# Two-layer network: gated recurrence and attention, window pooling, gated feed-forward

A Trainium2 kernel in Tile, and a series of changes to it. Each change is traced through the code, then its result is given.

The kernel keeps 544 token columns of `x` in SBUF as eight 128-row blocks, and runs a recurrence-and-attention layer, a pooling layer, a feed-forward part after each, and a final norm. TensorE multiplies operands split into a high and a low float32r part, three matmuls per block, into PSUM banks from `psm`, `pacc` and later `pone`; the feed-forward gate and up products use a seven-product block scheme in `strassen`, or `plain` for the first pair of the second layer. ScalarE makes the high parts and the activations, VectorE the low parts and the sums, while `supply` loads and splits weights into the slots listed in `spare`. The counters `beat` and `step` place delayed work in the code order. Tile adds the semaphores and hands out slots, and `manual_schedule` keeps the named engines in code order.

## The inputs

The reference program's inputs, by name, type and shape:

~~~text
x_prompt: float32 [1, 512, 1024]
x_sample: float32 [1, 32, 1024]
cache_sb_k: float32 [1, 1, 512, 8, 64]
cache_sb_v: float32 [1, 1, 512, 8, 64]
state_lru_h: float32 [1, 1, 512]
state_lru_conv: float32 [1, 1, 3, 512]
state_pool: float32 [1, 1, 15, 1024]
hyb_w_in: float32 [1, 1024, 2560]
hyb_conv_w: float32 [1, 4, 512]
hyb_conv_b: float32 [1, 512]
hyb_rg_w: float32 [1, 8, 64, 64]
hyb_rg_b: float32 [1, 512]
hyb_ig_w: float32 [1, 8, 64, 64]
hyb_ig_b: float32 [1, 512]
hyb_lambda: float32 [1, 512]
hyb_w_out: float32 [1, 1024, 1024]
pool_w: float32 [1, 4, 256, 256]
pool_scale: float32 [1, 1024]
norm_mix: float32 [2, 1024]
norm_ffn: float32 [2, 1024]
ffn_gate: float32 [2, 1024, 2816]
ffn_up: float32 [2, 1024, 2816]
ffn_down: float32 [2, 2816, 1024]
norm_final: float32 [1024]
~~~

## The kernel

This version passes the check below. Parts that the changes do not touch are left out, as marked.

~~~python
import math
from contextlib import ExitStack
import concourse.bass as bass
import concourse.tile as tile
from concourse import mybir
from concourse.masks import make_identity
from concourse._compat import with_exitstack
F32 = mybir.dt.float32
F32R = mybir.dt.float32r
AF = mybir.ActivationFunctionType
ALU = mybir.AluOpType
P = 128
NS, NP = 32, 512
T = NS + NP
HN = T // 2
HALVES = ((0, slice(0, HN)), (1, slice(HN, T)))
LAST = (slice(0, NS + 256), slice(NS + 256, T))
D = 1024
KD = D // P
NH, DH = 8, 64
DR = 512
DFF = 2816
EPS = 1e-6
LT = 547
WINDOWS = (2, 4, 8, 16)
# ... lines 26 to 33 left out
):
    nc = tc.nc
    ve, ac, gp, pe = nc.vector, nc.scalar, nc.gpsimd, nc.tensor
    cst = ctx.enter_context(tc.tile_pool(name="cst", bufs=1))
    big = ctx.enter_context(tc.tile_pool(name="big", bufs=1))
    s2 = ctx.enter_context(tc.tile_pool(name="s2", bufs=2))
    psm = ctx.enter_context(tc.tile_pool(name="psm", bufs=2, space=bass.MemoryType.PSUM))
    pguard = tc.tile_pool(name="pacc", bufs=2, space=bass.MemoryType.PSUM, reuse_waits="tile")
    pacc = pguard.__enter__()
    def opened(name, side, bufs=1):
        guard = tc.tile_pool(name=name, bufs=bufs, side=side, reuse_waits="tile")
        return guard, guard.__enter__()
    lg, lp = opened("lp", "left")
    sl = ctx.enter_context(tc.tile_pool(name="sl", bufs=1, side="right"))
# ... lines 48 to 50 left out
    def nm(s):
        uid[0] += 1
        return f"{s}_{uid[0]}"
    def accp():
        return pacc.tile([P, 2, 512], F32, tag="acc", name=nm("acc"))
    def small(t="sm"):
        return psm.tile([P, 512], F32, tag=t, name=nm(t))
    turn = {"sA": 0, "sB": 0}
    def scr(t):
        i = turn[t] % 3 + 3 * (t == "sB")
        turn[t] += 1
        return sl.tile([P, 1024], F32, tag=f"w{i}", name=nm(t))
    rr = lambda ap: ap.bitcast(F32R)
    def half(ap):
        return ap.rearrange("p (a b) -> p a b", a=2)
    nosync = mybir.DependencyInfo(mybir.DependencyClass.NoSync, mybir.DependencyReason.DATA)
    phases = [[], []]
    def phase(table):
        ins = ac.preload_act_table_set(table).ins
        for p in phases[1]:
            tc.add_manual_dep(ins, p.name, nosync, reason="table")
        phases[0], phases[1] = [ins], []
    def act(*a, **k):
        i = ac.activation(*a, **k).ins
        for p in phases[0]:
            tc.add_manual_dep(i, p.name, nosync, reason="table")
        phases[1].append(i)
# ... lines 78 to 85 left out
    gvec = cst.tile([KD, P], F32, name="gvec")
    ac.dma_start(gvec, norm_mix[0].rearrange("(k p) -> k p", p=P))
    ident = cst.tile([P, P], F32, name="ident")
    make_identity(nc, ident)
    ones = cst.tile([P, P], F32, name="ones")
    gp.memset(ones, 1.0)
    eps = cst.tile([P, 1], F32, name="eps")
    gp.memset(eps, EPS)
    vec = cst.tile([96, P], F32, name="vec")
# ... lines 95 to 109 left out
    m01 = cst.tile([P, NS], F32, name="m01")
# ... lines 111 to 114 left out
    mone = cst.tile([P, NS], F32, name="mone")
    gp.tensor_scalar(mone, m01, -1.0, 1.0, op0=ALU.mult, op1=ALU.add)
    cols0 = cst.tile([P, KD], F32, name="cols0")
# ... lines 118 to 120 left out
    cols = cst.tile([P, 96], F32, name="cols")
    col = lambda i: cols[:, i : i + 1] if i >= KD else cols0[:, i : i + 1]
    def load_w(src, nk):
        raw = wp.tile([P, 8, P], F32, tag="raw", name=nm("raw"))
        nc.sync.dma_start(raw[:, :nk], src.rearrange("(k p) m -> p k m", p=P))
        hi = wp.tile([P, 8, P], F32R, tag="whi", name=nm("whi"))
        ac.activation(hi[:, :nk], raw[:, :nk], AF.Copy)
        lo = wp.tile([P, 8, P], F32R, tag="wlo", name=nm("wlo"))
        ve.tensor_tensor(lo[:, :nk], raw[:, :nk], hi[:, :nk].bitcast(F32), op=ALU.subtract)
        return hi, lo
    def mm3(ps, w, wi, xh, xl, first, last, parts):
        wh, wl = w
        seq = [(wh, xh), (wh, xl), (wl, xh)]
        for j, (a, b) in enumerate(seq):
            for h, s in parts:
                pe.matmul(ps[:, h, : s.stop - s.start], lhsT=a[:, wi, :], rhs=b[:, s],
                          start=first and j == 0, stop=last and j == 2)
    def gemm_steps(ps, src, xh, xl, order=None, parts=HALVES):
        n = src.shape[0] // P
        step = 8 if n == 8 else n // 2
        w = [None]
        def one(pos, j, i):
            if j == 0:
                w[0] = load_w(src[pos * P : (pos + step) * P, :], step)
            mm3(ps, w[0], i, xh[pos + i], xl[pos + i], pos + j == 0, pos + j == n - 1, parts)
# ... lines 146 to 150 left out
    x = big.tile([P, KD, T], F32, name="x")
    def finish_rs(ss, parts):
        rt = s2.tile([P, 8], F32, tag="rt", name=nm("rt"), bufs=1)
        for r, c0, c1 in parts:
            act(rt[r, c0:c1], ss[r, c0:c1], AF.Sqrt, bias=eps[r], scale=1.0 / D)
            ve.reciprocal(rt[r, c0:c1], rt[r, c0:c1])
        return rt
    def spread(r, rt, ts):
        pb = small(), small()
        for t, s in enumerate(ts):
            n = s.stop - s.start
            o = pb[0][:, P * t : P * t + n] if t < 4 else pb[1][:, :n]
            pe.transpose(o, rt[:n, t : t + 1].to_broadcast([n, P]), ident[:n, :n])
        ac.activation(r[:, ts[0].start : ts[3].stop], pb[0], AF.Copy)
        ac.activation(r[:, ts[4]], pb[1][:, : ts[4].stop - ts[4].start], AF.Copy)
    class Norm:
        def __init__(self, gcol):
            self.gcol = gcol
            self.xh, self.xl = [], []
            self.acc = s2.tile([P, T + NS], F32, tag="nacc", name=nm("nacc"), bufs=1)[:, :T]
        def square(self, k):
            if k == 0:
                ac.activation(self.acc, x[:, k], AF.Square)
            else:
                t = s2.tile([P, T + NS], F32, tag="nsq", name=nm("nsq"), bufs=1)[:, :T]
                ac.activation(t, x[:, k], AF.Square)
                ve.tensor_add(self.acc, self.acc, t)
        def tiles(self, k):
            return [lp.tile([P, T], F32R, tag=f"x{p}{k}", name=nm("x" + p)) for p in "hl"]
        def split(self, k, f=None):
            g = col(self.gcol + k)
            h, l = self.tiles(k)
            (f or ac.activation)(h, x[:, k], AF.Copy, scale=g)
            ve.scalar_tensor_tensor(l, x[:, k], g, h.bitcast(F32), op0=ALU.mult, op1=ALU.subtract)
            self.xh.append(h)
            self.xl.append(l)
        def add(self, k):
            self.split(k)
            self.square(k)
        def rs_tok(self, parts):
            phase("sqrt_and_others")
            pr = small()
            sl = []
            for r0, c, a in parts:
                o = (slice(r0, r0 + a.shape[1]), c, c + 1)
                pe.matmul(pr[o[0], c : c + 1], lhsT=a, rhs=ones[:, 0:1], start=True, stop=True)
                sl.append(o)
            return finish_rs(pr, [(slice(0, P), 0, 4)] + sl[4:])
        def rs(self):
            r = self.r = s2.tile([P, T], F32, tag="rs", name=nm("rs"), bufs=1)
            ts = [slice(P * t, min(T, P * (t + 1))) for t in range(5)]
            rt = self.rs_tok([(0, t, self.acc[:, s]) for t, s in enumerate(ts)])
            return lambda: spread(r, rt, ts)
    class Norm2(Norm):
        def tiles(self, k):
            b = fb(k, "xs")
            return rr(b[:, :T]), rr(b[:, T:])
    class Forms(Norm):
        names = ("b11", "n1", "n2", "b21", "t3", "t4", "b22")
        def __init__(self, gcol, t0):
            super().__init__(gcol)
            self.f, self.d, self.t0 = {}, {}, t0
        def tmp(self, i):
            b = hp.tile([P, T], F32, tag=f"h{'hl'[i % 2]}{self.t0 + i // 2}", name=nm("tmp"))
            return b[:, :HN], b[:, HN:]
        def form(self, n):
            if n not in self.f:
                i = 2 * self.names.index(n)
                if i == 12:
                    b = fb(12, n)
                    b = b[:, :1088], b[:, 1088:]
                else:
                    b = fb(i, n), fb(i + 1, n)
                self.f[n] = [rr(t).rearrange("p (k c) -> p k c", k=4) for t in b]
            return self.f[n]
        def put(self, n, j, src, scale=None):
            h, l = [t[:, j] for t in self.form(n)]
            if scale is None:
# ... lines 229 to 233 left out
        def add(self, k):
            j, g = k % 4, col(self.gcol + k)
            x0, x1 = x[:, k, :HN], x[:, k, HN:]
            if k < 4:
                if j % 2 == 0:
                    self.d[j], self.d[j + 1] = self.tmp(j // 2)
                d = self.d[j]
                self.put("b11", j, x0, g)
                ve.tensor_tensor(d, x0, x1, op=ALU.subtract)
                self.put("n1", j, d, g)
            else:
                d, g0 = self.d[j], col(self.gcol + j)
                (t, q), (r, _) = self.tmp(2 + 2 * (j % 3)), self.tmp(3 + 2 * (j % 3))
                ac.activation(t, x1, AF.Copy, scale=g)
                ve.scalar_tensor_tensor(q, d, g0, t, op0=ALU.mult, op1=ALU.add)
                self.put("n2", j, q, -1.0)
                self.put("b21", j, x0, g)
                ve.scalar_tensor_tensor(r, x[:, j, HN:], g0, t, op0=ALU.mult, op1=ALU.subtract)
                self.put("t3", j, r, -1.0)
                ve.scalar_tensor_tensor(q, x0, g, q, op0=ALU.mult, op1=ALU.subtract)
                self.put("t4", j, q, -1.0)
                self.put("b22", j, t)
            self.square(k)
    class LateForms(Forms):
# ... lines 258 to 264 left out
        def tmp2(self, i):
            return [hp.tile([P, T], F32R if i > 3 else F32, tag=f"h{p}{i}", name=nm("tmp")) for p in "hl"]
        def add(self, k, at):
            gk, (j, i) = col(self.gcol + k), (k % 4, k % 4 // 2)
            bs = [(x[:, k, s], *self.block(k, h)) for h, s in HALVES]
            for src, h, _ in bs:
                ac.activation(h, src, AF.Copy, scale=gk)
            sq = self.acc if k == 0 else hp.tile([P, T], F32, tag=f"h{'hl'[k % 2]}0", name=nm("nsq"))
            ac.activation(sq, x[:, k], AF.Square)
            def low():
                for src, h, l in bs:
                    ve.scalar_tensor_tensor(l, src, gk, h.bitcast(F32), op0=ALU.mult, op1=ALU.subtract)
                if k:
                    ve.tensor_add(self.acc, self.acc, sq)
            if k == 0:
                two = lambda t: t.rearrange("p (j c) -> p j c", j=2)
                self.d, self.t, self.q = [[two(b) for b in self.tmp2(n)] for n in (2, 1, 3)]
            d, t = self.d[i][:, j % 2], self.t[i][:, j % 2]
            at(1, low)
            if k < 4:
                h, l = [b[:, j] for b in self.form("n1")]
                at(1, lambda: ve.tensor_tensor(d, x[:, k, :HN], x[:, k, HN:], op=ALU.subtract))
                at(2, lambda: ac.activation(h, d, AF.Copy, scale=gk))
                at(3, lambda: ve.scalar_tensor_tensor(l, d, gk, h.bitcast(F32), op0=ALU.mult, op1=ALU.subtract))
            else:
                at(1, lambda: ac.activation(t, x[:, k, HN:], AF.Copy, scale=gk))
        def sum(self, n, i, at):
            g = lambda k: col(self.gcol + k)
            d, t, q = [b[i] for b in (self.d, self.t, self.q)]
            o = d if n == "t3" else q
            h, l = [b[:, 2 * i : 2 * i + 2] for b in self.form(n)]
            def value():
                for j in range(2):
                    k = 2 * i + j
                    if n == "n2":
                        ve.scalar_tensor_tensor(q[:, j], d[:, j], g(k), t[:, j], op0=ALU.mult, op1=ALU.add)
                    elif n == "t3":
                        ve.scalar_tensor_tensor(d[:, j], x[:, k, HN:], g(k), t[:, j], op0=ALU.mult, op1=ALU.subtract)
                    else:
                        ve.scalar_tensor_tensor(q[:, j], x[:, 4 + k, :HN], g(4 + k), q[:, j], op0=ALU.mult, op1=ALU.subtract)
            at(0, value)
            at(1, lambda: ac.activation(h, o, AF.Copy, scale=-1.0))
            at(2, lambda: ve.scalar_tensor_tensor(l, o, -1.0, h.bitcast(F32), op0=ALU.mult, op1=ALU.subtract))
# ... lines 308 to 327 left out
    ss = cst.tile([P, 8], F32, name="ss")
# ... lines 329 to 331 left out
    phase("sqrt_and_others")
    rt = finish_rs(ss, [(slice(0, P), 0, 4), (slice(0, NS), 4, 5)])
    rs = s2.tile([P, T], F32, tag="rs", name="rs0", bufs=1)
    spread(rs, rt, [slice(NS + P * t, NS + P * (t + 1)) for t in range(4)] + [slice(0, NS)])
    rsv = half(rs)
    kcs = [lp.tile([P, 512], F32, tag=f"kc{i}", name=nm("kc")) for i in range(2)]
    bdr, bdi = [t.rearrange("p (c o) -> p c o", c=4) for t in kcs]
    for t, src in ((bdr, rg_w), (bdi, ig_w)):
        gp.memset(t, 0.0)
        wv = src[0].rearrange("(c two) i o -> two i c o", two=2)
        gp.dma_start(t[0:64, :, 0:64], wv[0])
        gp.dma_start(t[64:128, :, 64:128], wv[1])
    sp = cst.tile([P, 4], F32, name="sp")
    lq_ = cst.tile([P, 4], F32, name="lq_")
    ly = cst.tile([P, 4], F32, name="ly")
    ly2 = cst.tile([P, 4], F32, name="ly2")
# ... lines 348 to 362 left out
    spm4 = cst.tile([P, 4], F32, name="spm4")
    ve.tensor_scalar(spm4, sp, -4.0, None, op0=ALU.mult)
    sp2 = cst.tile([P, 4], F32, name="sp2")
    ve.tensor_scalar(sp2, sp, 2.0, None, op0=ALU.mult)
    gb = cst.tile([P, 8], F32, name="gb")
    ve.tensor_scalar(gb, cols[:, 68:76], 0.5, None, op0=ALU.mult)
    stt = cst.tile([P, 4, 8], F32, name="stt")
    H, lru = [], []
    for c in range(4):
        ps = accp()
        gemm(ps, W0[:, 1536 + P * c : 1536 + P * (c + 1)], n0.xh, n0.xl)
        U = scr("sA")
# ... lines 375 to 379 left out
        Y = scr("sB")
# ... lines 381 to 386 left out
        tr = hp.tile([P, 548], F32, tag=f"hh{4 + c}", name=nm("tr"))
        ti = hp.tile([P, 548], F32, tag=f"hl{c}", name=nm("ti"))
# ... lines 389 to 394 left out
        a = hp.tile([P, 548], F32, tag=f"hh{c}", name=nm("a"))
        act(a[:, :LT], tr[:, :LT], AF.Exp, bias=spm4[:, c : c + 1], scale=spm4[:, c : c + 1])
        act(tr[:, :LT], tr[:, :LT], AF.Tanh, bias=sp2[:, c : c + 1], scale=sp2[:, c : c + 1])
        lru.append((a, tr, ti))
    phase("sqrt_and_others")
    for c in range(4):
        a, tr, ti = lru[c]
        act(tr[:, :LT], tr[:, :LT], AF.Sqrt, scale=0.25)
        ve.scalar_tensor_tensor(tr[:, :LT], a[:, :LT], 1.0, tr[:, :LT], op0=ALU.add, op1=ALU.mult)
        gp.tensor_mul(ti[:, :LT], ti[:, :LT], tr[:, :LT])
        h = hp.tile([P, T], F32, tag=f"hl{4 + c}", name=nm("H"))
        ve.tensor_tensor_scan(h[:, 0:NS], a[:, 0:NS], ti[:, 0:NS], col(80 + c), op0=ALU.mult, op1=ALU.add)
        ve.tensor_tensor_scan(h[:, NS:], a[:, 35:LT], ti[:, 35:LT], 0.0, op0=ALU.mult, op1=ALU.add)
        gp.tensor_copy(stt[:, c, 0:1], h[:, T - 1 : T])
        gp.tensor_copy(stt[:, c, 1:2], h[:, NS - 1 : NS])
        H.append(h)
    phase("sigmoid_and_others")
    def states_out():
# ... lines 413 to 415 left out
        sto = s2.tile([P, 512], F32, tag="wt", name="sto")
# ... lines 417 to 425 left out
    vc = [lp.tile([P, 512], F32, tag=f"vc{t}", name=nm("vc")) for t in range(4)]
# ... lines 427 to 429 left out
    def cached_k(p):
        pk = small()
        for t in range(4):
            o = 512 * (t % 2) + P * p
            pe.transpose(pk[:, P * t : P * (t + 1)], kraw[t // 2][:, o : o + P], ident)
        kc = lp.tile([P, 512], F32, tag=f"kc{p}", name=nm("kc"))
        ac.activation(kc, pk, AF.Copy)
        kcT.append(kc)
    mh = [hp.tile([P, T], F32R, tag=f"hh{p}", name=nm("mh")) for p in range(4)]
    ml = [hp.tile([P, T], F32R, tag=f"hl{p}", name=nm("ml")) for p in range(4)]
    vtm = lp.tile([P, 2048], F32, tag="vtm", name="vtm").rearrange("p (t c) -> p t c", t=4)
    vsm = lp.tile([NS, 512], F32, tag="vsm", name="vsm")
    qT, kT = [], []
# ... lines 443 to 447 left out
    def unit_z(p, i):
        N = P * (i + 1)
# ... lines 450 to 467 left out
    def unit_t(p, i, r):
        N = P * (i + 1)
# ... lines 470 to 472 left out
        wt = s2.tile([P, 512], F32, tag="wt", name=nm("wt"))
# ... lines 474 to 485 left out
    def k_tok(p):
# ... lines 487 to 489 left out
        ko = big.tile([P, 512], F32, tag="ko", name=nm("ko"))
        ac.activation(ko, pk, AF.Copy)
        nc.sync.dma_start(k_p[0, 0].rearrange("(t p) h d -> p t (h d)", p=P)[:, :, P * p : P * (p + 1)],
                          ko.rearrange("p (t c) -> p t c", t=4))
    def k_smp(p):
        pk = small()
        pe.transpose(pk[:NS, :P], kT[p][:, 0:NS], ident)
        ks = big.tile([P, 512], F32, tag="ko", name=nm("ks"))
        ac.activation(ks[:NS, :P], pk[:NS, :P], AF.Copy)
        nc.sync.dma_start(k_s[0, 0].rearrange("t h d -> t (h d)")[:, P * p : P * (p + 1)], ks[:NS, :P])
    def v_tok(p):
        pk = small()
        for t in range(4):
            pe.transpose(pk[:, P * t : P * (t + 1)], vT[p][:, NS + P * t : NS + P * (t + 1)], ident)
        ac.activation(vtm[:, :, P * p : P * (p + 1)], pk.rearrange("p (t c) -> p t c", t=4), AF.Copy)
    def v_smp(p):
        pk = small()
        pe.transpose(pk[:NS, :P], vT[p][:, 0:NS], ident)
        ac.activation(vsm[:, P * p : P * (p + 1)], pk[:NS, :P], AF.Copy)
    vT = []
    parts = {}
    def split_in(name, p, t):
        i = 4 if name == "q" else 6
        h = hp.tile([P, 512], F32R, tag=f"hh{i}", name=nm(name + "h"))
        l = hp.tile([P, 512], F32R, tag=f"hh{i + 1}", name=nm(name + "l"))
        ac.activation(h, t[:, NS:T], AF.Copy)
        ve.tensor_tensor(l, t[:, NS:T], h.bitcast(F32), op=ALU.subtract)
        parts[name, p] = h, l
    def qkv(p):
        pq, pk, pv = accp, accp, accp
        def q_out(ps):
            q = hp.tile([P, T], F32, tag=f"hh{8 + p}", name=nm("q"))
            ve.scalar_tensor_tensor(half(q[:, :T]), ps[:, :, :HN], DH ** -0.5, rsv, op0=ALU.mult, op1=ALU.mult)
            qT.append(q)
            split_in("q", p, q)
        def k_out(ps):
            k = hp.tile([P, T], F32, tag=f"hl{8 + p}", name=nm("k"))
            ve.tensor_mul(half(k[:, :T]), ps[:, :, :HN], rsv)
            kT.append(k)
            split_in("k", p, k)
        def v_out(ps):
            v = s2.tile([P, T], F32, tag=("nacc", "nsq")[p % 2], name=nm("v"), bufs=1)
            ve.tensor_mul(half(v[:, :T]), ps[:, :, :HN], rsv)
            vT.append(v)
        return [f for j, out in enumerate((q_out, k_out, v_out))
                for f in steps(W0[:, 512 * j + P * p : 512 * j + P * (p + 1)], n0.xh, n0.xl, out)]
    def steps(src, xh, xl, out, **k):
        ps = []
        def first(f):
            ps.append(accp())
            fs.extend(gemm_steps(ps[0], src, xh, xl, **k))
        fs = []
        def go(j):
            if j == 0:
                first(None)
            fs[j]()
            if j == KD - 1:
                out(ps[0])
        return [lambda j=j: go(j) for j in range(KD)]
    def v_out():
        nc.sync.dma_start(v_p[0, 0].rearrange("(t p) h d -> p t (h d)", p=P), vtm)
        nc.sync.dma_start(v_s[0, 0].rearrange("t h d -> t (h d)"), vsm)
    at = big.tile([P, P], F32, tag="at", name="at")
    def sample_z(r):
        s = slice(64 * r, 64 * r + 64)
        zp, zq = small("z"), small("z")
        for p in range(4):
            o = slice(32 * p, 32 * p + 32)
            lq = qT[p][s, 0:NS]
            pe.matmul(zp[o, :512], lhsT=lq, rhs=kcT[p][s], start=True, stop=True)
# ... lines 560 to 568 left out
    def sample_t(r, new):
        z = wts["s", r]
        pw = small()
        wt = s2.tile([P, 512], F32, tag="wt", name=nm("wt"))
# ... lines 573 to 591 left out
    def sample_out():
        pt = small()
        pe.transpose(pt[:, :P], at, ident)
        for p in range(4):
            ac.activation(mh[p][:, 0:NS], pt[:, NS * p : NS * (p + 1)], AF.Copy)
        for p in range(4):
            ve.tensor_tensor(ml[p][:, 0:NS], pt[:, NS * p : NS * (p + 1)], mh[p][:, 0:NS].bitcast(F32), op=ALU.subtract)
    def gate(c):
        def out(ps):
            g = hp.tile([P, T], F32, tag=f"hh{4 + c}", name=nm("G"))
            ve.tensor_mul(half(g), ps[:, :, :HN], rsv)
            t = s2.tile([P, T], F32, tag=("nacc", "nsq")[c % 2], name=nm("gt"), bufs=1)
            ac.activation(t, g, AF.Square, scale=0.044715 ** 0.5)
            ve.scalar_tensor_tensor(t, t, 1.0, g, op0=ALU.add, op1=ALU.mult)
            act(t, t, AF.Tanh, scale=(2.0 / math.pi) ** 0.5)
            ve.scalar_tensor_tensor(t, t, 1.0, g, op0=ALU.add, op1=ALU.mult)
            ve.scalar_tensor_tensor(t, t, 0.5, H[c], op0=ALU.mult, op1=ALU.mult)
            h = hp.tile([P, T], F32R, tag=f"hh{4 + c}", name=nm("mh"))
            l = hp.tile([P, T], F32R, tag=f"hl{4 + c}", name=nm("ml"))
            ac.activation(h, t, AF.Copy)
            ve.tensor_tensor(l, t, h.bitcast(F32), op=ALU.subtract)
            mh.append(h)
            ml.append(l)
        return steps(W0[:, 2048 + P * c : 2048 + P * (c + 1)], n0.xh, n0.xl, out)
    def add_x(ps, m):
        ve.tensor_add(half(x[:, m]), half(x[:, m]), ps[:, :, :HN])
    n1 = []
    def mix_out(m):
        def out(ps):
            add_x(ps, m)
            if m > 1:
                n1[0].add(m)
        return steps(w_out[0][:, P * m : P * (m + 1)], mh, ml, out, order=(4, 5, 6, 0, 1, 2, 7, 3))
    main = [f for p in range(4) for f in qkv(p)] + [f for c in range(4) for f in gate(c)]
    main += [f for pair in zip(mix_out(0), mix_out(1)) for f in pair]
    small_ones = [(4 + 2 * p, cached_k, p) for p in range(4)] + [(20, states_out)]
    us = []
    for p in range(4):
        at_k, at_v = 24 * p + 15 + 3, 24 * p + 23 + 3
        small_ones += [(at_k, k_tok, p), (at_k + 2, k_smp, p), (at_v, v_tok, p), (at_v + 3, v_smp, p)]
        us += [(at_k + 1 + 5 * i, at_v + 2, (unit_z, unit_t, unit_o), (p, i)) for i in range(4)]
    us += [(110 + 6 * r, 0, (sample_z, sample_t, sample_o), (r,)) for r in range(2)]
    free = 0
# ... lines 635 to 649 left out
    lp2 = ctx.enter_context(tc.tile_pool(name="lp2", bufs=1, side="left", reuse_waits="tile"))
    def fb(i, n):
        return lp2.tile([P, 2176 if i == 12 else 1088], F32, tag=f"fb{i}", name=nm(n))
    spare, held = list(range(6)), {}
    def slot(n, dt=F32):
        i = spare.pop(0)
        t = (sl if i < 6 else sl2).tile([P, 1024], dt, tag=f"w{i}", name=nm(n))
        held[id(t)] = t, i
        return t
    def give(*ts):
        for t in ts:
            spare.append(held.pop(id(t))[1])
    v = lambda ap: ap.rearrange("p (u k m) -> p u k m", u=2, k=4)
    PAIRS = DFF // P // 2
    class Steps:
        def __init__(self):
            self.now, self.todo = 0, []
        def later(self, n, f):
            self.todo.append((self.now + n, f))
        def tick(self, sup=None):
            self.now += 1
            due = [t for t in self.todo if t[0] <= self.now]
            self.todo = [t for t in self.todo if t[0] > self.now]
            for _, f in due:
                f()
            if sup:
                sup.ahead()
# ... lines 677 to 680 left out
    class Supply:
        def __init__(self, l, plain=False):
            self.l, self.raw, self.w, self.start = l, {}, {}, None
            self.ops = []
# ... lines 685 to 689 left out
            self.ops.sort(key=lambda o: o[0])
        def due(self, fp):
            k = (fp - 1) // 2
            fs = [f for f in (4 * k - 2, 4 * k - 1, 4 * k + 1, 4 * k) if f >= 0]
            return fs if fp else [], (0, 1) if fp == PAIRS else (1 - fp % 2,)
        def rows(self, fp, at):
            fs, hs = self.due(fp)
            for (t0, t1), (f, h) in zip(at, [(f, h) for h in hs for f in fs[::2]]):
# ... lines 698 to 705 left out
        def load(self, at, n, f):
            def go():
                self.raw[n] = slot(f"r{n[0]}")
                f(self.raw[n])
            self.op(at, 1, go)
        def split(self, at, n, *drop):
            def go():
                hi, lo, raw = slot(f"h{n[0]}", F32R), slot(f"l{n[0]}", F32R), self.raw[n]
                ac.activation(hi, raw, AF.Copy)
                ve.tensor_tensor(lo, raw, hi.bitcast(F32), op=ALU.subtract)
                self.w[n] = hi, lo
                give(*[self.raw.pop(d) for d in drop])
            self.op(at, 2, go)
        def blocks(self, at, n, *which):
# ... lines 720 to 728 left out
        def add(self, at, n, a, b, *drop):
            def go():
                t = self.raw[n] = slot(f"r{n[0]}")
                ve.tensor_add(t, self.raw[a], self.raw[b])
                give(*[self.raw.pop(d) for d in drop])
            self.op(at, 1, go)
        def pair(self, fp):
            n = lambda s: (s, fp)
            f0, f1 = 2 * fp, 2 * fp + 1
# ... lines 738 to 751 left out
            self.split(10, n("t4"), n("t4"))
        def plain(self, fp):
            for j, (t0, t1) in enumerate(((-20, -12), (-18, -10), (-9, -5), (-8, -4))):
                n = f"a{j // 2 + 1}{j % 2 + 1}", fp
                self.blocks(t0, n, (2 * fp + j // 2, j % 2))
                self.split(t1, n, n)
        def ahead(self):
            if self.start is None:
                self.start = beat.now
            while self.ops and self.ops[0][0] <= beat.now - self.start and len(spare) >= self.ops[0][1]:
                self.ops.pop(0)[2]()
        def need(self, n):
            while n not in self.w:
                self.ops.pop(0)[2]()
            return self.w[n]
        def done(self, n):
            give(*self.w.pop(n))
    supply = Supply(0)
    supply.need(("t1", 0))
    n1.append(Forms(16, 8))
    n1[0].add(0)
    n1[0].add(1)
    for m in range(2, KD):
        for f in mix_out(m):
            f()
    for guard in (wg, hg, pguard):
        guard.__exit__(None, None, None)
    hp = ctx.enter_context(tc.tile_pool(name="hp2", bufs=1, side="right", reuse_waits="tile"))
    sc = ctx.enter_context(tc.tile_pool(name="sc2", bufs=2, side="right", reuse_waits="tile"))
    sl2 = ctx.enter_context(tc.tile_pool(name="sl2", bufs=1, side="right", reuse_waits="tile"))
    spare += range(6, 17)
    pone = ctx.enter_context(tc.tile_pool(name="pone", bufs=4, space=bass.MemoryType.PSUM, reuse_waits="tile"))
    def one(n):
        return pone.tile([P, 512], F32, tag="one", name=nm(n))
    ORDER = (("a11", "b11"), ("t1", "n1"), ("t2", "n2"), ("t3", "t3"), ("a12", "b21"), ("a22", "t4"), ("t4", "b22"))
    def hidden(n, t, f, hid):
        a, b = [hp.tile([P, T], F32R, tag=f"h{p}{f % 6}", name=nm("h" + p)) for p in "hl"]
        def low():
            ve.tensor_tensor(b, t, a.bitcast(F32), op=ALU.subtract)
            hid[f] = a, b
        beat.later(n, lambda: ac.activation(a, t, AF.Copy))
        beat.later(n + 1, low)
    def plain(sup, nin, hid):
        s, out = [sc.tile([P, 2 * T], F32, tag=t, bufs=1, name=nm(t)).rearrange("p (f c) -> p f c", f=2) for t in "su"]
        acc = {}
        def mm(i, us, k, bank=None):
            for u in us:
                n = f"a{i + 1}{k // 4 + 1}", 0
                wh, wl = [v(w)[:, u, k % 4] for w in sup.need(n)]
                for h in range(2):
                    if k == 0:
                        acc[i, u, h] = bank()[:, :HN]
                    bh, bl = nin.block(k, h)
                    for j, (a, b) in enumerate(((wh, bh), (wh, bl), (wl, bh))):
                        pe.matmul(acc[i, u, h], lhsT=a, rhs=b, start=k == 0 and j == 0, stop=k == KD - 1 and j == 2,
                                  skip_group_check=True)
            if k % 4 == 3 and us[-1]:
                sup.done(n)
        def gate_out(i):
            for h, c in HALVES:
                ve.tensor_mul(s[:, i, c], acc[i, 0, h], nin.r[:, c])
            beat.later(1, lambda: act(s[:, i], s[:, i], AF.Silu))
            beat.later(2, lambda: ve.tensor_mul(s[:, i], s[:, i], nin.r))
        def up_out(i):
            for h, c in HALVES:
                ve.tensor_mul(out[:, i, c], acc[i, 1, h], s[:, i, c])
            hidden(1, out[:, i], i, hid)
        return mm, gate_out, up_out
    def strassen(sup, nin, fp, hid):
        st = {}
        def product(i, u):
            if i == 0 and u == 0:
                st["s"], st["u"] = [sc.tile([P, 2 * T], F32, tag=t, bufs=1, name=nm(t)).rearrange("p (f c) -> p f c", f=2) for t in "su"]
            if i == 0:
                st["abc", u] = [sc.tile([P, HN], F32, tag=t, name=nm(t)) for t in "abc"]
            bank = "XZXXYXZ"[i]
            first = i in (0, 1, 4)
            if first:
                st[bank, u] = (small("z") if bank == "Z" else one("xy"))[:, :HN]
            o = st[bank, u]
            a, b = ORDER[i]
            (wh, wl), (bh, bl) = [v(w) for w in sup.need((a, fp))], nin.form(b)
            beat.tick(sup)
            mms = [m for k in range(4) for m in ((wh[:, u, k], bh[:, k]), (wh[:, u, k], bl[:, k]))]
            mms += [(wl[:, u, k], bh[:, k]) for k in range(4)]
            for n, (lt, r) in enumerate(mms):
                pe.matmul(o, lhsT=lt, rhs=r, start=first and n == 0, stop=n == 11, skip_group_check=True)
            if u:
                sup.done((a, fp))
            pa, pb, pc = st["abc", u]
            s, out = st["s"], st["u" if u else "s"]
            h0, h1 = slice(0, HN), slice(HN, T)
            def gate(j):
                ve.tensor_mul(s[:, j, h1], s[:, j, h1], nin.r[:, h1])
                beat.later(1, lambda: act(s[:, j], s[:, j], AF.Silu))
                beat.later(2 if j else 1, lambda: ve.tensor_mul(s[:, j], s[:, j], nin.r))
            if i == 0:
                ac.activation(pa, o, AF.Copy)
            elif i == 2:
                ac.activation(pb, o, AF.Copy)
            elif i == 3:
                ac.activation(pc, o, AF.Copy)
                Z = st["Z", u]
                beat.later(1, lambda: ve.scalar_tensor_tensor(out[:, 1, h1], Z, -1.0, pc, op0=ALU.mult, op1=ALU.subtract))
            elif i == 4:
                ve.tensor_tensor(out[:, 0, h0], o, pa, op=ALU.add)
                if not u:
                    beat.later(1, lambda: ve.tensor_mul(s[:, 0, h0], s[:, 0, h0], nin.r[:, h0]))
            elif i == 5 and u == 0:
                ve.scalar_tensor_tensor(s[:, 1, h0], o, -1.0, nin.r[:, h0], op0=ALU.mult, op1=ALU.mult)
                gate(1)
            elif i == 5:
                def up():
                    ve.scalar_tensor_tensor(out[:, 1, h0], o, -1.0, s[:, 1, h0], op0=ALU.mult, op1=ALU.mult)
                    ve.tensor_mul(out[:, 1, h1], out[:, 1, h1], s[:, 1, h1])
                beat.later(1, up)
                hidden(2, out[:, 1], 2 * fp + 1, hid)
            elif i == 6 and u == 0:
                ve.tensor_tensor(s[:, 0, h1], o, pb, op=ALU.add)
                gate(0)
            elif i == 6:
                ve.tensor_tensor(out[:, 0, h1], o, pb, op=ALU.add)
                beat.later(1, lambda: ve.tensor_mul(out[:, 0], out[:, 0], s[:, 0]))
                hidden(1, out[:, 0], 2 * fp, hid)
        return [lambda i=i, u=u: product(i, u) for i in range(7) for u in range(2)]
    def ffn(sup, nin, after=None, mid={}, last=None, first=None):
        hid = {} if first is None else first
        def down(fp):
            fs, hs = sup.due(fp)
            def bank(m, hf, s):
                beat.tick(sup)
                while any(f not in hid for f in fs):
                    beat.tick(sup)
                c = slice(P * (m % 4), P * (m % 4 + 1))
                ps = small()[:, :HN]
                for i, f in enumerate(fs):
                    (wh, wl), (a, b) = sup.row(f, m // 4), hid[f]
                    for j, (lt, r) in enumerate(((wh, a), (wh, b), (wl, a))):
                        pe.matmul(ps, lhsT=lt[:, c], rhs=r[:, s], start=i == 0 and j == 0,
                                  stop=i == len(fs) - 1 and j == 2)
                xs = x[:, m, s]
                ve.tensor_add(xs, xs, ps)
                if hf and m % 4 == 3:
                    for f in fs[::2]:
                        sup.done((f // 2, m // 4))
            return [lambda a=(m, hf, s): bank(*a) for h in hs for m in range(4 * h, 4 * h + 4) for hf, s in HALVES] if fs else []
        def last_down():
# ... lines 899 to 917 left out
            for h in range(2):
                for f in fs[::2]:
                    sup.done((f // 2, h))
        for fp in range(PAIRS):
            if fp or first is None:
                prods, sums = strassen(sup, nin, fp, hid), down(fp)
                for n, f in enumerate(prods):
                    if (fp, n) in mid:
                        mid[fp, n]()
                    f()
                    few = len(sup.due(fp)[0]) < 4
                    for _ in range(n > 3 if few else 0 if n < 5 else 3 if n == 5 else 1):
                        if sums:
# ... lines 931 to 937 left out
    BW = HN - NS - P
    NL = 512 - P - 3 * BW
    TS = [(NS, P)] + [(NS + P - 15 + BW * t, P) for t in range(3)] + [(T - NL - 15, NL + 15), (0, NS)]
    bm = hp.tile([P, 4 * BW], F32, name="bm").rearrange("p (g c) -> p g c", g=4)
    bf = hp.tile([P, 512], F32, name="bf").rearrange("p (g c) -> p g c", g=4)
    bl = big.tile([P, 512], F32, tag="ko", name="bl")[:, : 4 * (NL + NS)].rearrange("p (g c) -> p g c", g=4)
# ... lines 944 to 947 left out
    eye = big.tile([P, P], F32, name="eye")[:, :BW]
    eyl = cst.tile([P, NL], F32, name="eyl")[: NL + 15]
    def bands(*gs):
        if 0 in gs:
            gp.memset(eye, 1.0)
# ... lines 953 to 977 left out
    def pool_load():
# ... lines 979 to 982 left out
        pool["hraw"] = s2.tile([P, 512], F32, tag="wt", name="hraw")
        gp.dma_start(pool["hraw"][:120, :P], st_pool[0, 0].rearrange("t (k p) -> (t k) p", p=P))
    hist = big.tile([P, P], F32, tag="at", name="hist")[:, :120].rearrange("p (k t) -> p k t", k=KD)
# ... lines 986 to 1002 left out
    n2 = []
    def after0(m, *_):
        if m == 0:
            n2.append(Norm2(8))
# ... lines 1007 to 1009 left out
        if m >= 4:
# ... lines 1011 to 1015 left out
            ve.tensor_tensor(pwl[g], pw[g], h.bitcast(F32), op=ALU.subtract)
    def scales(n):
        n.out = n.rs()
        phase("silu_and_others")
    ET = mybir.EngineType
    queues = {ET.PE, ET.DVE, ET.Activation, ET.SP}
    with tc.manual_schedule(engines=queues):
        ffn(supply, n1[0], after0, {(0, 3): lambda: scales(n1[0]), (0, 7): lambda: n1[0].out(), **{(2 * g + 2, 4): lambda g=g: bands(g) for g in range(4)},
                                    (PAIRS - 1, 7): pool_load,
                                    (PAIRS - 1, 12): lambda: pool_hist(0)}, lambda: [pool_hist(i) for i in (1, 2)])
    n2 = n2[0]
    pwh = pool["h"]
    pts = [ptb[0][:, 512 * i : 512 * (i + 1)] for i in range(2)]
    na30 = cst.tile([P, 30], F32, name="na30")
    pst = cst.tile([P, KD, 30], F32, name="pst")
# ... lines 1031 to 1050 left out
    def pool_state(hf):
        pq = one("pq")
        for k in range(4):
            pe.transpose(pq[:30, P * k : P * (k + 1)], pst[:, 4 * hf + k, :], ident)
        so = s2.tile([P, 512], F32, tag="wt", name=nm("so"))
        ac.activation(so[:30], pq[:30], AF.Copy, scale=rt[:30, 6:7])
        gp.dma_start(pl_s[0, 0][:, 512 * hf : 512 * (hf + 1)], so[0:15])
        gp.dma_start(pl_p[0, 0][:, 512 * hf : 512 * (hf + 1)], so[15:30])
    n3 = LateForms(16 + 8, 0)
    todo = {}
    def after(n, f):
        todo.setdefault(step[0] + n, []).append(f)
    def due():
        step[0] += 1
        for f in todo.pop(step[0], []):
            f()
# ... lines 1067 to 1086 left out
    with tc.manual_schedule(engines=queues):
# ... lines 1088 to 1091 left out
        def into(t, i):
            banks[t, i] = (small if t == 0 and not i else lambda: small("z") if t < 3 and not i else one("pi"))()
            pool_in(banks[t, i], t, i)
        def mid(*ts):
            for n, (t, i) in enumerate(ts):
                pool_mid(banks[t, i], t, i, n % 2)
        supply.need(("a12", 0))
        for _ in range(2):
            supply.ops.pop(0)[2]()
        for t in range(6):
            into(t, 0)
        rt = n2.rs_tok([(0, j, a2[:, c : c + n]) for j, (c, n) in enumerate(TS)] + [(0, 6, na30)])
        into(0, 1)
        mid(*[(t, 0) for t in (3, 4, 0, 1, 2, 5)])
        supply.need(("a21", 0))
        into(1, 1)
        into(2, 1)
        mid((0, 1), (1, 1))
        supply.need(("a22", 0))
        for m in range(KD):
            pool_out(m)
            if m < 3:
                into(m + 3, 1)
                mid((m + 2, 1))
                if m:
                    pool_state(m - 1)
            else:
                if m == 3:
                    mid((5, 1))
                    first = {}
                    mm, gate_out, up_out = plain(supply, n3, first)
                beat.tick(supply)
                mm(0, (0, 1), m - 3, lambda: one("f0"))
        give(*ptm, *ptb)
        n3.sum("n2", 0, lambda n, f: after(n + 1, f))
        n3.sum("n2", 1, lambda n, f: after(n + 3, f))
        for i, n in enumerate(("t3", "t3", "t4", "t4")):
            n3.sum(n, i % 2, lambda n, f, i=i: after((5, 6, 10, 12)[i] + n, f))
        after(6, lambda: gate_out(0))
        after(9, lambda: gate_out(1))
        after(9, lambda: up_out(0))
        for m in range(11):
            if m == 2:
                scales(n3)
            if m == 4:
                n3.out()
            due()
            beat.tick(supply)
            if m < 3:
                mm(0, (0, 1), 5 + m, lambda: one("f0"))
            else:
                for k in range(2 * m - 6, 2 * m - 4):
                    mm(1, (k // 8,), k % 8, small if k > 7 else lambda: small("z"))
        beat.later(1, lambda: up_out(1))
        for n in sorted(todo):
            for f in todo[n]:
                beat.later(n - step[0], f)
    TT = [(slice(0, NS), y_s[0])] + [(slice(NS + P * t, NS + P * (t + 1)), y_p[0][P * t : P * (t + 1)]) for t in range(4)]
    def final(sup, hid):
# ... lines 1151 to 1153 left out
        fss = cst.tile([P, 16], F32, name="fss")
# ... lines 1155 to 1165 left out
        def add(t, fs, stop):
            s, _ = TT[t]
            n = s.stop - s.start
            for h in range(2):
                for i, f in enumerate(fs):
                    (wh, wl), (a, b) = sup.row(f, h), hid[f]
                    for j, (lt, r) in enumerate(((a, wh), (b, wh), (a, wl))):
                        pe.matmul(fin[t][h][:n], lhsT=lt[:, s], rhs=r, start=False,
                                  stop=stop and i == len(fs) - 1 and j == 2, skip_group_check=True)
        def out(t):
            s, dst = TT[t]
            n = s.stop - s.start
            y = slot("y")
            q = fss[:n, 3 * t : 3 * t + 3]
            for h in range(2):
                ac.activation(y[:n, 512 * h : 512 * (h + 1)], fin[t][h][:n], AF.Square, accum_out=q[:, h : h + 1])
            ve.tensor_add(q[:, 2:3], q[:, 0:1], q[:, 1:2])
            act(q[:, 2:3], q[:, 2:3], AF.Sqrt, bias=eps[:n], scale=1.0 / D)
            ve.reciprocal(q[:, 2:3], q[:, 2:3])
            for h in range(2):
                c = slice(512 * h, 512 * (h + 1))
                ve.scalar_tensor_tensor(y[:n, c], fin[t][h][:n], q[:, 2:3], grow[:n, c], op0=ALU.mult, op1=ALU.mult)
                (ac if h else nc.sync).dma_start(dst[:, c], y[:n, c])
            give(y)
# ... lines 1190 to 1202 left out
_INS = [
# ... lines 1204 to 1207 left out
_OUTS = [
# ... lines 1209 to 1214 left out
def kernel(**inputs):
# ... lines 1216 to 1222 left out
    for name in _INS:
        a = _np.ascontiguousarray(inputs[name])
        arrays[f"in_{name}_dram"] = a
        args.append(nc.dram_tensor(f"in_{name}_dram", a.shape, _mybir.dt.from_np(a.dtype), kind="ExternalInput").ap())
    for i, (shape, dtype) in enumerate(_OUTS):
        dt = _mybir.dt.from_np(_np.dtype(dtype))
        args.append(nc.dram_tensor(f"out_{i}_dram", shape, dt, kind="ExternalOutput").ap())
# ... lines 1230 to 1234 left out
~~~

## The check

Each version is built for the chip and then run in the instruction-level simulator with its race detector on. The run must end, and the outputs must be finite and agree with the reference within bounds. A version can fail by a data race (a PSUM bank conflict among them), a semaphore race, a deadlock, NaN or inf, wrong values, a read of memory that it has not written, or a refusal by the build. The simulator fills memory that was never written with NaN and refuses most reads of bytes that still belong to an earlier tile. Tile gives a tile its slot at its first write; tiles of one tag take their slots in the order in which the code first writes them, while other ready work may be reordered; a deadlock over slots is found when the kernel is built.

## Change 1, to the kernel above

This one passes the check and is taken as given; a later change starts from it.

~~~diff
--- before.py
+++ after.py
@@ -155,8 +155,8 @@
             act(rt[r, c0:c1], ss[r, c0:c1], AF.Sqrt, bias=eps[r], scale=1.0 / D)
             ve.reciprocal(rt[r, c0:c1], rt[r, c0:c1])
         return rt
-    def spread(r, rt, ts):
-        pb = small(), small()
+    def spread(r, rt, ts, bank):
+        pb = bank(), bank()
         for t, s in enumerate(ts):
             n = s.stop - s.start
             o = pb[0][:, P * t : P * t + n] if t < 4 else pb[1][:, :n]
@@ -165,7 +165,7 @@
         ac.activation(r[:, ts[4]], pb[1][:, : ts[4].stop - ts[4].start], AF.Copy)
     class Norm:
         def __init__(self, gcol):
-            self.gcol = gcol
+            self.gcol, self.bank = gcol, small
             self.xh, self.xl = [], []
             self.acc = s2.tile([P, T + NS], F32, tag="nacc", name=nm("nacc"), bufs=1)[:, :T]
         def square(self, k):
@@ -189,7 +189,7 @@
             self.square(k)
         def rs_tok(self, parts):
             phase("sqrt_and_others")
-            pr = small()
+            pr = self.bank()
             sl = []
             for r0, c, a in parts:
                 o = (slice(r0, r0 + a.shape[1]), c, c + 1)
@@ -200,7 +200,7 @@
             r = self.r = s2.tile([P, T], F32, tag="rs", name=nm("rs"), bufs=1)
             ts = [slice(P * t, min(T, P * (t + 1))) for t in range(5)]
             rt = self.rs_tok([(0, t, self.acc[:, s]) for t, s in enumerate(ts)])
-            return lambda: spread(r, rt, ts)
+            return lambda: spread(r, rt, ts, self.bank)
     class Norm2(Norm):
         def tiles(self, k):
             b = fb(k, "xs")
@@ -332,7 +332,7 @@
     phase("sqrt_and_others")
     rt = finish_rs(ss, [(slice(0, P), 0, 4), (slice(0, NS), 4, 5)])
     rs = s2.tile([P, T], F32, tag="rs", name="rs0", bufs=1)
-    spread(rs, rt, [slice(NS + P * t, NS + P * (t + 1)) for t in range(4)] + [slice(0, NS)])
+    spread(rs, rt, [slice(NS + P * t, NS + P * (t + 1)) for t in range(4)] + [slice(0, NS)], small)
     rsv = half(rs)
     kcs = [lp.tile([P, 512], F32, tag=f"kc{i}", name=nm("kc")) for i in range(2)]
     bdr, bdi = [t.rearrange("p (c o) -> p c o", c=4) for t in kcs]
@@ -771,9 +771,23 @@
     n1.append(Forms(16, 8))
     n1[0].add(0)
     n1[0].add(1)
-    for m in range(2, KD):
-        for f in mix_out(m):
-            f()
+    ORDER = (("a11", "b11"), ("t1", "n1"), ("t2", "n2"), ("t3", "t3"), ("a12", "b21"), ("a22", "t4"), ("t4", "b22"))
+    def block_product(sup, nin, fp, i, u, o, first):
+        a, b = ORDER[i]
+        (wh, wl), (bh, bl) = [v(w) for w in sup.need((a, fp))], nin.form(b)
+        mms = [m for k in range(4) for m in ((wh[:, u, k], bh[:, k]), (wh[:, u, k], bl[:, k]))]
+        mms += [(wl[:, u, k], bh[:, k]) for k in range(4)]
+        for n, (lt, r) in enumerate(mms):
+            pe.matmul(o, lhsT=lt, rhs=r, start=first and n == 0, stop=n == 11, skip_group_check=True)
+    early = {}
+    with tc.manual_schedule(engines={mybir.EngineType.PE}):
+        for m in range(2, KD):
+            if m == KD - 1:
+                for i, u in ((0, 0), (0, 1), (1, 0)):
+                    early[i, u] = small("z" if i else "sm")[:, :HN]
+                    block_product(supply, n1[0], 0, i, u, early[i, u], True)
+            for f in mix_out(m):
+                f()
     for guard in (wg, hg, pguard):
         guard.__exit__(None, None, None)
     hp = ctx.enter_context(tc.tile_pool(name="hp2", bufs=1, side="right", reuse_waits="tile"))
@@ -781,9 +795,9 @@
     sl2 = ctx.enter_context(tc.tile_pool(name="sl2", bufs=1, side="right", reuse_waits="tile"))
     spare += range(6, 17)
     pone = ctx.enter_context(tc.tile_pool(name="pone", bufs=4, space=bass.MemoryType.PSUM, reuse_waits="tile"))
+    n1[0].bank = lambda: one("sc")
     def one(n):
         return pone.tile([P, 512], F32, tag="one", name=nm(n))
-    ORDER = (("a11", "b11"), ("t1", "n1"), ("t2", "n2"), ("t3", "t3"), ("a12", "b21"), ("a22", "t4"), ("t4", "b22"))
     def hidden(n, t, f, hid):
         a, b = [hp.tile([P, T], F32R, tag=f"h{p}{f % 6}", name=nm("h" + p)) for p in "hl"]
         def low():
@@ -817,7 +831,7 @@
                 ve.tensor_mul(out[:, i, c], acc[i, 1, h], s[:, i, c])
             hidden(1, out[:, i], i, hid)
         return mm, gate_out, up_out
-    def strassen(sup, nin, fp, hid):
+    def strassen(sup, nin, fp, hid, early):
         st = {}
         def product(i, u):
             if i == 0 and u == 0:
@@ -920,7 +934,7 @@
                     sup.done((f // 2, h))
         for fp in range(PAIRS):
             if fp or first is None:
-                prods, sums = strassen(sup, nin, fp, hid), down(fp)
+                prods, sums = strassen(sup, nin, fp, hid, {} if fp or first is not None else early), down(fp)
                 for n, f in enumerate(prods):
                     if (fp, n) in mid:
                         mid[fp, n]()
@@ -1020,7 +1034,7 @@
     ET = mybir.EngineType
     queues = {ET.PE, ET.DVE, ET.Activation, ET.SP}
     with tc.manual_schedule(engines=queues):
-        ffn(supply, n1[0], after0, {(0, 3): lambda: scales(n1[0]), (0, 7): lambda: n1[0].out(), **{(2 * g + 2, 4): lambda g=g: bands(g) for g in range(4)},
+        ffn(supply, n1[0], after0, {(0, 5): lambda: scales(n1[0]), (0, 8): lambda: n1[0].out(), **{(2 * g + 2, 4): lambda g=g: bands(g) for g in range(4)},
                                     (PAIRS - 1, 7): pool_load,
                                     (PAIRS - 1, 12): lambda: pool_hist(0)}, lambda: [pool_hist(i) for i in (1, 2)])
     n2 = n2[0]
~~~

## Change 2, to the kernel above

~~~diff
--- before.py
+++ after.py
@@ -1137,10 +1137,10 @@
                 n3.out()
             due()
             beat.tick(supply)
-            if m < 3:
-                mm(0, (0, 1), 5 + m, lambda: one("f0"))
+            if m < 4:
+                mm(0, (0, 1), 4 + m, lambda: one("f0"))
             else:
-                for k in range(2 * m - 6, 2 * m - 4):
+                for k in range(2 * m - 8, 2 * m - 6):
                     mm(1, (k // 8,), k % 8, small if k > 7 else lambda: small("z"))
         beat.later(1, lambda: up_out(1))
         for n in sorted(todo):
~~~

The change lets the eleven-step loop call `mm(0, ...)` with `4 + m` in its first four steps and `mm(1, ...)` with `2 * m - 8` and the index after it in the rest. Two things are to be checked: whether each `k` enters `acc[0, u, h]` exactly once across both loops, and whether `acc[1, u, h]` receives every `k` before `gate_out(1)` and `up_out(1)` read it.

In the first loop `mm(0, (0, 1), m - 3, lambda: one("f0"))` runs for `m` 3 to 7, so `acc[0, u, h]` takes `k` 0 to 4. Steps 0 to 3 of the next loop now pass `4 + m`, which is 4, 5, 6 and 7. `start` requires `k == 0`, so the second `k` 4 starts nothing. The Trainium skill, in PSUM — Partial Sum Buffer, states that a matmul without the first flag adds where its bit is set. Block 4 is counted twice.

Steps 4 to 10 use `range(2 * m - 8, 2 * m - 6)`: seven steps of two, indices 0 to 13. Indices 0 to 7 fill `acc[1, 0, h]` by step 7. `after(9, lambda: gate_out(1))` fires at the ninth `due()`, step 8, and reads a whole sum.

Indices 8 to 13 give `acc[1, 1, h]` blocks 0 to 5; blocks 6 and 7 never enter. `up_out(1)` then reads six blocks of eight. Both faults pass through `hid` into `y_p` and `y_s`, the doubled block in `hid[0]` and the missing ones in `hid[1]`.

Verdict: it gives wrong values.

Result: the version gave wrong values.

~~~text
output 0 (1, 512, 1024): relative error 6.536e-02 (under 2e-2 is asked for); farthest at (0, 106, 642): 1.954311490058899 for 1.5399469137191772
output 1 (1, 32, 1024): relative error 6.248e-02 (under 2e-2 is asked for); farthest at (0, 5, 646): 1.7646628618240356 for 1.4395616054534912
output 2 (1, 1, 512, 8, 64): relative error 2.329e-06 (under 2e-2 is asked for); farthest at (0, 0, 311, 7, 43): 4.393826484680176 for 4.393857002258301
output 3 (1, 1, 512, 8, 64): relative error 2.334e-06 (under 2e-2 is asked for); farthest at (0, 0, 311, 4, 15): 3.99123477935791 for 3.9912631511688232
output 4 (1, 1, 512): relative error 2.900e-06 (under 2e-2 is asked for); farthest at (0, 0, 93): -1.8306913375854492 for -1.8306803703308105
[cut]
~~~

## Change 3, to the kernel above

~~~diff
--- before.py
+++ after.py
@@ -1102,7 +1102,7 @@
             into(t, 0)
         rt = n2.rs_tok([(0, j, a2[:, c : c + n]) for j, (c, n) in enumerate(TS)] + [(0, 6, na30)])
         into(0, 1)
-        mid(*[(t, 0) for t in (3, 4, 0, 1, 2, 5)])
+        mid(*[(t, 0) for t in range(6)])
         supply.need(("a21", 0))
         into(1, 1)
         into(2, 1)
@@ -1115,32 +1115,32 @@
                 mid((m + 2, 1))
                 if m:
                     pool_state(m - 1)
+            elif m == 3:
+                mid((5, 1))
+                first = {}
+                mm, gate_out, up_out = plain(supply, n3, first)
             else:
-                if m == 3:
-                    mid((5, 1))
-                    first = {}
-                    mm, gate_out, up_out = plain(supply, n3, first)
                 beat.tick(supply)
-                mm(0, (0, 1), m - 3, lambda: one("f0"))
+                mm(0, (0, 1), m - 4, lambda: one("f0"))
         give(*ptm, *ptb)
         n3.sum("n2", 0, lambda n, f: after(n + 1, f))
         n3.sum("n2", 1, lambda n, f: after(n + 3, f))
         for i, n in enumerate(("t3", "t3", "t4", "t4")):
-            n3.sum(n, i % 2, lambda n, f, i=i: after((5, 6, 10, 12)[i] + n, f))
+            n3.sum(n, i % 2, lambda n, f, i=i: after((5, 6, 11, 13)[i] + n, f))
         after(6, lambda: gate_out(0))
-        after(9, lambda: gate_out(1))
+        after(10, lambda: gate_out(1))
         after(9, lambda: up_out(0))
-        for m in range(11):
+        for m in range(12):
             if m == 2:
                 scales(n3)
             if m == 4:
                 n3.out()
             due()
             beat.tick(supply)
-            if m < 3:
-                mm(0, (0, 1), 5 + m, lambda: one("f0"))
+            if m < 4:
+                mm(0, (0, 1), 4 + m, lambda: one("f0"))
             else:
-                for k in range(2 * m - 6, 2 * m - 4):
+                for k in range(2 * m - 8, 2 * m - 6):
                     mm(1, (k // 8,), k % 8, small if k > 7 else lambda: small("z"))
         beat.later(1, lambda: up_out(1))
         for n in sorted(todo):
~~~

The change starts `mm(0, ...)` one `pool_out` step later, lengthens the following loop to twelve steps with shifted indices, delays `gate_out(1)` and the `t4` sums by one, and reorders six `mid` calls. Two things are to be checked: whether the loops give `acc` each `k` exactly once, and whether `gate_out(1)` at its new step reads `acc[1, 0, h]` only after its last matmul.

Step `m == 3` of the first loop builds `plain` and calls no `mm`; `mm(0, (0, 1), m - 4, lambda: one("f0"))` then runs for `m` 4 to 7, so `k` is 0 to 3. Steps 0 to 3 of the next loop pass `4 + m`, 4 to 7. Steps 4 to 11 use `range(2 * m - 8, 2 * m - 6)`, eight steps of two, indices 0 to 15. `k // 8` sends 0 to 7 to `acc[1, 0, h]` and 8 to 15 to `acc[1, 1, h]`. Every sum gets its eight blocks once, block 0 first with `start`.

`due()` runs before `mm` in each step, so `after(10, lambda: gate_out(1))` fires at step 9. The last indices of `acc[1, 0, h]`, 6 and 7, were issued at step 7. `gate_out(0)` at step 5 follows block 7 at step 3 and `n3.out()` at step 4. `up_out(1)` is queued after the loop. Every `mm` call stands one step later than before, so it reads no block sooner after `pool_out` than it did. The `t4` sums still end three ticks past the loop, 15 less twelve, before product (5, 0).

The six `mid` pairs are unchanged and all precede `into(1, 1)`. Only `t` 3 and 4 exchange `n % 2`; `t` 1, as wide in `TS` as `t` 3, already takes 1, and `t` 4 already takes 0 at `i` 1.

Verdict: it passes the check.

Result: the version passed the check.

## Change 4, on top of change 1

~~~diff
--- before.py
+++ after.py
@@ -841,17 +841,14 @@
             bank = "XZXXYXZ"[i]
             first = i in (0, 1, 4)
             if first:
-                st[bank, u] = (small("z") if bank == "Z" else one("xy"))[:, :HN]
+                st[bank, u] = early.get((i, u)) or (small("z") if bank == "Z" else one("xy"))[:, :HN]
             o = st[bank, u]
-            a, b = ORDER[i]
-            (wh, wl), (bh, bl) = [v(w) for w in sup.need((a, fp))], nin.form(b)
+            sup.need((ORDER[i][0], fp))
             beat.tick(sup)
-            mms = [m for k in range(4) for m in ((wh[:, u, k], bh[:, k]), (wh[:, u, k], bl[:, k]))]
-            mms += [(wl[:, u, k], bh[:, k]) for k in range(4)]
-            for n, (lt, r) in enumerate(mms):
-                pe.matmul(o, lhsT=lt, rhs=r, start=first and n == 0, stop=n == 11, skip_group_check=True)
+            if (i, u) not in early:
+                block_product(sup, nin, fp, i, u, o, first)
             if u:
-                sup.done((a, fp))
+                sup.done((ORDER[i][0], fp))
             pa, pb, pc = st["abc", u]
             s, out = st["s"], st["u" if u else "s"]
             h0, h1 = slice(0, HN), slice(HN, T)
~~~

The change makes `strassen` take its bank from `early` where one exists, skip that product, and call `block_product` for the others. Two things are to be checked: whether the banks in `early` keep their partial sums from the early matmuls until the last read of `st[bank, u]`, and whether the four `one` slots suffice for the Y banks together with the `sc` tiles of `rs_tok` and `spread`.

`psm` has two slots per tag: `early[0, 0]` and `early[0, 1]` hold both `sm` slots, `early[1, 0]` one of two `z` slots. Product 0 carried `start`; products 2, 3 and 5 have `first` false, and the Trainium skill, in PSUM — Partial Sum Buffer, says such matmuls add where the bit is set. X is last read by the work of `i == 5`, Z by that of `i == 6`.

Until then `mix_out` writes `accp` banks, `down(0)` is empty because `due(0)` gives no `fs`, and `rs_tok` and `spread` take `self.bank`, which is `one`. Z for `u` 1 takes the second `z` slot. Each tile fills its own 2 KiB bank and keeps its slot until its last accessor, so the sums survive.

The `one` tiles in code order are `pr` at `(0, 5)`, two of `spread` at `(0, 8)`, and the Y banks at products (4, 0) and (4, 1). That is five for four slots. The fifth reuses the slot of `pr`, whose only readers are the `AF.Sqrt` calls of `finish_rs`, issued inside `rs_tok` and needing nothing issued later.

Verdict: it passes the check.

Result: the version passed the check.

## Change 5, on top of change 3

~~~diff
--- before.py
+++ after.py
@@ -1102,7 +1102,7 @@
             into(t, 0)
         rt = n2.rs_tok([(0, j, a2[:, c : c + n]) for j, (c, n) in enumerate(TS)] + [(0, 6, na30)])
         into(0, 1)
-        mid(*[(t, 0) for t in range(6)])
+        mid(*[(t, 0) for t in (3, 4, 0, 1, 2, 5)])
         supply.need(("a21", 0))
         into(1, 1)
         into(2, 1)
@@ -1126,11 +1126,11 @@
         n3.sum("n2", 0, lambda n, f: after(n + 1, f))
         n3.sum("n2", 1, lambda n, f: after(n + 3, f))
         for i, n in enumerate(("t3", "t3", "t4", "t4")):
-            n3.sum(n, i % 2, lambda n, f, i=i: after((5, 6, 11, 13)[i] + n, f))
+            n3.sum(n, i % 2, lambda n, f, i=i: after((5, 6, 10, 12)[i] + n, f))
         after(6, lambda: gate_out(0))
-        after(10, lambda: gate_out(1))
+        after(9, lambda: gate_out(1))
         after(9, lambda: up_out(0))
-        for m in range(12):
+        for m in range(11):
             if m == 2:
                 scales(n3)
             if m == 4:
~~~

The change puts the `mid` order, the `t4` steps and the `gate_out(1)` step back to their earlier values and shortens the `m` loop from twelve steps to eleven. Two things are to be checked: whether `gate_out(1)` at step 8 follows the last matmul into `acc[1, 0, h]`, and whether the index `2 * m - 8` still takes `mm(1, ...)` through all sixteen values of `k`.

`due()` runs before `mm` in each step and raises `step[0]` first, so `after(9, lambda: gate_out(1))` fires at step 8. Steps 4 to 7 send the indices 0 to 7 of `range(2 * m - 8, 2 * m - 6)` to `acc[1, 0, h]`, since `k // 8` is 0. All eight blocks are issued before `gate_out(1)` reads them. `acc[0, u, h]` is whole too: `m - 4` gives 0 to 3 in the first loop and `4 + m` gives 4 to 7.

`range(11)` ends at `m` 10. Steps 4 to 10 are seven steps of two, so `k` runs from 0 to 13, while sixteen values are needed. `acc[1, 1, h]` gets indices 8 to 13, blocks 0 to 5. Indices 14 and 15, blocks 6 and 7, are never multiplied: 256 of the 1024 input rows are missing.

After the loop `up_out(1)` multiplies this partial sum by `s` and `hidden` stores it as `hid[1]`. No instruction is pending that Tile could wait for, so the short sum flows on into `y_p` and `y_s`.

Verdict: it gives wrong values.

Result: the version gave wrong values.

~~~text
output 0 (1, 512, 1024): relative error 4.133e-02 (under 2e-2 is asked for); farthest at (0, 173, 831): -0.22800427675247192 for -0.49213168025016785
output 1 (1, 32, 1024): relative error 3.860e-02 (under 2e-2 is asked for); farthest at (0, 16, 713): -1.5681161880493164 for -1.391116976737976
output 2 (1, 1, 512, 8, 64): relative error 2.329e-06 (under 2e-2 is asked for); farthest at (0, 0, 311, 7, 43): 4.393826484680176 for 4.393857002258301
output 3 (1, 1, 512, 8, 64): relative error 2.334e-06 (under 2e-2 is asked for); farthest at (0, 0, 311, 4, 15): 3.99123477935791 for 3.9912631511688232
output 4 (1, 1, 512): relative error 2.900e-06 (under 2e-2 is asked for); farthest at (0, 0, 93): -1.8306913375854492 for -1.8306803703308105
[cut]
~~~
